# A change to a kernel

A Trainium2 kernel in Tile for eight cores. Each change is traced through the code before it is run; then its result is given, and at the end why.

## The inputs

From the reference program:

~~~python
D_MODEL = 1024
BATCH = 1
SEQ = 1024
DEPTH = 2
N_MIXERS = 2
N_POOL_LAYERS = (DEPTH + 1) // 2
N_MLSTM_LAYERS = DEPTH // 2
POOL_WINDOWS = (2, 4, 8, 16)
N_POOL_GROUPS = len(POOL_WINDOWS)
POOL_GROUP_DIM = D_MODEL // N_POOL_GROUPS
N_HEADS = 4
DV = D_MODEL // N_HEADS
DQK = DV // 2
CHUNK = 64
QK_W = N_HEADS * DQK
V_W = N_HEADS * DV
MLSTM_IN_W = 2 * QK_W + 2 * V_W + 2 * N_HEADS
D_FF = int(math.ceil(8 * D_MODEL / 3 / 256) * 256)
EPS = 1e-6
kernel_name = "hybrid_pool_mlstm_swiglu_trunk"
_drawn_inputs = setup_float32
def setup_float32(seed: int = 0) -> dict:
    key = jax.random.key(0)
    ks = jax.random.split(key, 16)
    f32 = jnp.float32
    nrm = lambda k, shape, s: jax.random.normal(k, shape, f32) * s
    fgate_bias = jnp.linspace(3.0, 6.0, N_HEADS, dtype=f32)
    gate_bias = jnp.concatenate([
        nrm(ks[6], (N_MLSTM_LAYERS, N_HEADS), 0.1),
        fgate_bias[None, :] + nrm(ks[7], (N_MLSTM_LAYERS, N_HEADS), 0.1)], axis=-1)
    return {
        "x": nrm(ks[0], (BATCH, SEQ, D_MODEL), 1.0),
        "pool_norm": 1.0 + nrm(ks[1], (N_POOL_LAYERS, D_MODEL), 0.02),
        "pool_w": nrm(ks[2], (N_POOL_LAYERS, N_POOL_GROUPS, POOL_GROUP_DIM, POOL_GROUP_DIM), POOL_GROUP_DIM ** -0.5),
        "pool_scale": 0.5 + nrm(ks[3], (N_POOL_LAYERS, D_MODEL), 0.05),
        "mlstm_norm": 1.0 + nrm(ks[4], (N_MLSTM_LAYERS, D_MODEL), 0.02),
        "mlstm_w_in": nrm(ks[5], (N_MLSTM_LAYERS, D_MODEL, MLSTM_IN_W), D_MODEL ** -0.5),
        "mlstm_gate_bias": gate_bias,
        "mlstm_head_norm": 1.0 + nrm(ks[8], (N_MLSTM_LAYERS, V_W), 0.02),
        "mlstm_w_out": nrm(ks[9], (N_MLSTM_LAYERS, V_W, D_MODEL), V_W ** -0.5),
        "ffn_norm": 1.0 + nrm(ks[10], (DEPTH, D_MODEL), 0.02),
        "ffn_w_in": nrm(ks[11], (DEPTH, D_MODEL, 2 * D_FF), D_MODEL ** -0.5),
        "ffn_w_out": nrm(ks[12], (DEPTH, D_FF, D_MODEL), D_FF ** -0.5),
        "final_norm": 1.0 + nrm(ks[13], (D_MODEL,), 0.02),
    }
def setup_float32(seed=0):
    import zlib
    import numpy as np
    out = dict(_drawn_inputs(seed))
    spreads = {}
    factors = {'pool_norm': 4.416, 'mlstm_norm': 3.206, 'mlstm_head_norm': 6.903, 'final_norm': 2.741}
    for name, (base, spread) in spreads.items():
        noise = np.random.default_rng([zlib.crc32(name.encode()), seed]).standard_normal(out[name].shape)
        drawn = base * np.exp(spread * noise) if base else spread * noise
        out[name] = __import__('jax').numpy.asarray(drawn.astype(out[name].dtype))
    for name, factor in factors.items():
        out[name] = (out[name] * factor).astype(out[name].dtype)
    return out
def setup_inputs():
    return {k: jnp.asarray(v).astype(jnp.bfloat16) for k, v in setup_float32(0).items()}
~~~

## The kernel

This version passes the check below. Parts that the changes do not touch are left out, as marked.

~~~python
import numpy as np
import ml_dtypes
import concourse.bass as bass
from concourse import mybir
from concourse.libnrt import (
    PhysicalAddress,
    get_dma_mask_from_physical,
    logical_to_physical_core_id,
)
F32 = mybir.dt.float32
BF16 = mybir.dt.bfloat16
ACTF = mybir.ActivationFunctionType
# ... lines 13 to 15 left out
D = 1024
KB = 8
T = 256
DFF = 2816
FH = DFF // 2
NF = FH // 128
# ... lines 22 to 33 left out
def _band_tables():
    band = np.zeros((4, 128, 4, 144), np.float32)
    band1 = np.zeros((128, 4, 128), np.float32)
# ... lines 37 to 66 left out
def kernel(tc, ins, outs):
# ... lines 68 to 71 left out
    pr = pid // 2
# ... lines 73 to 80 left out
    band1_d = nc.inline_tensor(band1_np.astype(bft).reshape(128, 4 * 128), name="bandd")
# ... lines 82 to 86 left out
    with ExitStack() as es:
        es.enter_context(tc.manual_schedule(engines={mybir.EngineType.PE, mybir.EngineType.Activation, mybir.EngineType.DVE}))
        const = es.enter_context(tc.tile_pool(name="const", bufs=1))
        wpool = es.enter_context(tc.tile_pool(name="wts", bufs=1))
        act_p = es.enter_context(tc.tile_pool(name="acts", bufs=1))
        work = es.enter_context(tc.tile_pool(name="work", bufs=3))
        ps = es.enter_context(tc.tile_pool(name="psum", bufs=1, space=bass.MemoryType.PSUM))
        def bank(dt=F32):
            return ps.tile([128, 512 if dt == F32 else 1024], dt, name="bank", tag="bank", bufs=8)
        SYNC = mybir.DependencyInfo(mybir.DependencyClass.Sync, mybir.DependencyReason.DATA)
        x = ins["x"]
        identb = const.tile([128, 128], BF16, name="identb")
        xh = act_p.tile([16, D], BF16, name="xh", tag="vt")
        xb = act_p.tile([128, 2, D], BF16, name="xb", tag="og")
        band = act_p.tile([128, 4, 144], BF16, name="band", tag="gT")
        band1 = act_p.tile([128, 4, 128], BF16, name="band1", tag="kw")
# ... lines 103 to 126 stand in the diff
            depth = depth_now[0]
            inst = nc.sync.dma_start(dst, src)
            if len(loads) >= depth:
                tc.add_manual_dep(inst.ins, loads[-depth].ins.name, SYNC, reason="few loads in flight")
            loads.append(inst)
        w_in = ins["ffn_w_in"]
        w_out = ins["ffn_w_out"]
        wi = [[None] * 4 for _ in range(2)]
        wo = [[None] * 4 for _ in range(2)]
        def load_ffn(l, small_loads=None):
            for c, (b0, nb) in enumerate(CHUNKS):
                n = nb * 128
                tg = wpool.tile([128, KB, n], BF16, name=f"wg{l}{c}", tag=f"wg{c}")
                tu = wpool.tile([128, KB, n], BF16, name=f"wu{l}{c}", tag=f"wu{c}")
                for kh in range(2):
                    for t_, off in ((tg, 0), (tu, DFF)):
                        src = w_in[l, :, bass.ds(par * FH + (off + b0 * 128), n)].rearrange("(kb p) n -> p kb n", p=128)
# ... lines 144 to 147 left out
            for c, (b0, nb) in enumerate(CHUNKS):
                t_ = wpool.tile([128, nb, D], BF16, name=f"wo{l}{c}", tag=f"wo{c}")
# ... lines 150 to 154 left out
        wm = ins["mlstm_w_in"]
        wgt = wpool.tile([128, KB, 4], BF16, name="wgt")
        tabs = const.tile([128, 3, 128], F32, name="tabs")
        tri, maskbig, identf = tabs[:, 0, :], tabs[:, 1, :], tabs[:, 2, :]
        gb = const.tile([128, 4], BF16, name="gb")
        coef = const.tile([128, 16], F32, name="coef")
        gfin = const.tile([128, D], BF16, name="gfin")
        def cols(off, n):
            return wm[0, :, bass.ds(off, n)].rearrange("(kb p) n -> p kb n", p=128)
        def small_loads():
            nc.sync.dma_start(tabs[:], tab_d[:, :].rearrange("p (a t) -> p a t", a=3))
            nc.sync.dma_start(gb[:, 0:2], ins["mlstm_gate_bias"][0, bass.ds(par * 2, 2)].partition_broadcast(128))
# ... lines 167 to 173 stand in the diff
        wv, wog = wvo[:, :, 0:512], wvo[:, :, 512:1024]
        wmo = wpool.tile([128, 4, D], BF16, name="wmo")
        nc.sync.dma_start(wgt[:, :, 0:2], cols(par * 2 + 3072, 2))
        nc.sync.dma_start(wgt[:, :, 2:4], cols(par * 2 + 3076, 2))
        for kh in range(2):
            ks = slice(kh * 4, kh * 4 + 4)
# ... lines 180 to 182 left out
        for kh in range(2):
            ks = slice(kh * 4, kh * 4 + 4)
            wload(wog[:, ks], cols(par * 512 + 2048, 512)[:, ks])
        wmo_src = ins["mlstm_w_out"][0].rearrange("(b p) d -> p b d", p=128)
        for kh in range(2):
            wload(wmo[:, kh * 2 : kh * 2 + 2], wmo_src[:, kh * 2 : kh * 2 + 2])
        load_ffn(1)
        nc.sync.dma_start(gfin[:], ins["final_norm"][:].partition_broadcast(128))
        nc.scalar.preload_act_table_set(LNEXP)
        ones1 = const.tile([128, 128], BF16, name="ones1")
        nc.vector.memset(ones1[:], 1.0)
        wrm = const.tile([128, 512], BF16, name="wrm")
        nc.vector.memset(wrm[:], 0.0)
        ssq = const.tile([128, 4], F32, name="ssq")
        nc.vector.memset(ssq[:], 1.0)
        epsb = const.tile([128, 1], F32, name="epsb")
        nc.vector.memset(epsb[:], EPS)
        lneps = const.tile([128, 1], F32, name="lneps")
        nc.vector.memset(lneps[:], float(np.log(EPS)))
        ones_d = const.tile([128, 128], BF16, name="ones_d")
        nc.vector.memset(ones_d[:], 1.0 / D)
        ones_h = const.tile([128, 128], BF16, name="ones_h")
        nc.vector.memset(ones_h[:], 1.0 / 256)
        onesf = const.tile([128, 128], F32, name="onesf")
        nc.vector.memset(onesf[:], 1.0)
        zer = const.tile([128, 128], F32, name="zer")
        nc.vector.memset(zer[:], 0.0)
        def keep_warm(n):
# ... lines 211 to 217 stand in the diff
        rs = const.tile([128, 4], F32, name="rs")
        def ssq_split(src, np_, c):
            nc.scalar.activation(junk[0][0:np_, :], src[:, 0:512], ACTF.Square, accum_out=ssq[0:np_, c : c + 1])
            nc.vector.scalar_tensor_tensor(
                junk[1][0:np_, :], src[:, 512:D], 1.0, src[:, 512:D], op0=ALU.mult, op1=ALU.mult, accum_out=ssv[0:np_, c : c + 1]
            )
        def rstd_small(dst, src):
            nc.scalar.activation(dst, src, ACTF.Ln, scale=1.0 / D, bias=epsb[:])
            nc.scalar.activation(dst, dst, ACTF.Exp, scale=-0.5)
        def transposes(b):
            xp = bank(BF16)
# ... lines 229 to 277 stand in the diff
            nc.scalar.activation(sq, src, ACTF.Square)
            return sq
        def norm_mm(sqp, sqs, n0, n1):
            n = n1 - n0
            for jj in range(n):
                nc.tensor.matmul(sqp, lhsT=ones_d[:], rhs=sqs[:, jj, :], start=n0 + jj == 0, stop=n0 + jj == KB - 1)
        def rstd(sqp, n):
            rb = work.tile([128, n], F32, name="rb", tag=f"rb{n}", bufs=2)
            nc.scalar.activation(rb[:], sqp, ACTF.Ln, bias=epsb[:])
            nc.scalar.activation(rb[:], rb[:], ACTF.Exp, scale=-0.5)
            return rb
        def scale_h(xn, gv, rb, hs):
            for j in range(KB):
# ... lines 291 to 318 stand in the diff
                norm_mm(sqp[:, 0:128], r[dq], dq * 4, dq * 4 + 4)
            rb = rstd(sqp[:, 0:128], 128)
            scale_h(xn, gv, rb, HS[hf])
        xn0 = act_p.tile([128, KB, T], BF16, name="xn0", tag="xn")
        a0 = act_p.tile([128, NF, T], BF16, name="a0", tag="ffa")
        fblk = [(c, i) for c, (b0, nb) in enumerate(CHUNKS) for i in range(nb)]
        def ffn0_mm(gus, fs, hs, by_k):
            order = [(f, half, k) for f in fs for half in range(2) for k in range(KB)]
            if by_k:
                order = [(f, half, k) for k in range(KB) for f in fs for half in range(2)]
            n = hs.stop - hs.start
            for f, half, k in order:
                c, i = fblk[f]
                nc.tensor.matmul(
# ... lines 333 to 339 stand in the diff
        def ffn0_act(gu, f):
# ... lines 341 to 362 stand in the diff
        rcv = act_p.tile([128, 3, 520], BF16, name="rcv")
        scv = act_p.tile([128, 3, 4], F32, name="scv")
        def pair_send(cc, pieces):
            for arm in tc.SwitchCoreId([POOL], n=128):
                dst = arm.pa.phys ^ 1
                assert dst == logical_to_physical_core_id(arm.logical ^ 1, 0, trn_type="TRN2")
# ... lines 369 to 375 left out
        def quad_send(cc, src, dst, sem):
            for arm in tc.SwitchCoreId([POOL], n=128):
# ... lines 378 to 386 left out
                for k in range(3):
                    pa, _ = _bounce(arm.pa.phys, dsts[k])
                    transfers.append(
                        bass.RemoteDMATransfer(
                            dma_engine_mask=masks[k],
                            srcs=[src],
                            dsts=[bass.Dst(dst[:, k, :], rid=pa.rid, pnc=pa.pnc, write_sem=sem.sem)],
# ... lines 394 to 399 left out
        def out_half(mm, hf, hook1=None, hook2=None):
            hs = HS[hf]
            for dq in range(2):
                op = bank()
                for jj in range(4):
                    if dq == 1 and jj == 0 and hook1:
                        hook1()
                    if dq == 1 and jj == 2 and hook2:
                        hook2()
                    mm(dq * 4 + jj, op[:, jj * 128 : (jj + 1) * 128], hs)
                nc.scalar.copy(sb[:, hf, dq, :], op[:])
                hq = hT[:, dq * 4 : dq * 4 + 4, hs]
                nc.vector.tensor_tensor(hq, hq, op[:].rearrange("p (j t) -> p j t", j=4), op=ALU.add)
        def send_half(cc, rv, hf, sems):
            inc = pair_send(cc, [(rv[:, hf, dq, :], sb[:, hf, dq, :], sems[hf * 2 + dq]) for dq in range(2)])
            for dq in range(2):
                cc.wait_inc(sems[hf * 2 + dq], inc, acquire=[rv[:, hf, dq, :]])
        def recv_half(rv, hf):
            hs = HS[hf]
            r = []
            for dq in range(2):
                hq = hT[:, dq * 4 : dq * 4 + 4, hs]
                nc.vector.tensor_tensor(hq, hq, rv[:, hf, dq, :].rearrange("p (j t) -> p j t", j=4), op=ALU.add)
                r.append(square(hq, 4))
# ... lines 424 to 433 stand in the diff
            nc.scalar.preload_act_table_set(LNEXP)
            def mm_ffn0(j, o, hs):
                for c, (b0, nb) in enumerate(CHUNKS):
                    for i in range(nb):
                        f = b0 + i
                        nc.tensor.matmul(
                            o, lhsT=wo[0][c][:, i, j * 128 : (j + 1) * 128], rhs=a0[:, f, hs], start=f == 0, stop=f == NF - 1
                        )
            xm = act_p.tile([128, KB, T], BF16, name="xm", tag="xn")
            st = {}
            out_half(mm_ffn0, 0)
            send_half(cc, rv0, 0, cc.sems[0:4])
            out_half(
                mm_ffn0,
                1,
                lambda: st.update(r=recv_half(rv0, 0)),
                lambda: norm_half(st["r"], 0, xm, g_ml),
            )
            send_half(cc, rv0, 1, cc.sems[0:4])
# ... lines 453 to 458 left out
            qT = act_p.tile([128, 2, T], BF16, name="qT")
# ... lines 460 to 503 left out
            def proj_k(tb):
                o = proj_T(wk, 2, HS[tb])
                nc.vector.tensor_copy(kT[:, :, HS[tb]], o)
            def proj_q(tb):
                o = proj_T(wq, 2, HS[tb])
                nc.scalar.activation(qT[:, :, HS[tb]], o, ACTF.Copy, scale=float(128**-0.5))
            def gate_ln(tb):
                nc.scalar.activation(og[:, tb], og[:, tb], ACTF.Ln, bias=1.0)
                nc.scalar.activation(og[:, tb], og[:, tb], ACTF.Exp, scale=-1.0)
            def gate_hn(tb):
                for b in range(4):
                    nc.vector.tensor_scalar(og[:, tb, b, :], og[:, tb, b, :], hn[:, b : b + 1], None, op0=ALU.mult)
            def proj_o(tb):
                o = proj_T(wog, 4, HS[tb])
                nc.scalar.activation(og[:, tb], o, ACTF.Exp, scale=-1.0)
                gate_ln(tb)
                gate_hn(tb)
            gates_v(0)
            r1 = recv_half(rv0, 1)
            proj_k(0)
            cums(0)
# ... lines 525 to 530 stand in the diff
            cums(1)
            bcasts(1)
            sc = act_p.tile([128, 4], F32, name="sc")
            nc.vector.tensor_copy(sc[:, 2:4], Ml[:, :, T - 1])
            nc.vector.tensor_copy(sc[:, 0:2], Bb[:, :, T - 1])
            quad_send(cc, sc[:], scv[:], cc.sems[8])
            nam = work.tile([128, 2], F32, name="nam", bufs=1)
            nc.vector.tensor_scalar(nam[:], sc[:, 2:4], -1.0, None, op0=ALU.mult)
            wst = work.tile([128, 2, 2], F32, name="wst", bufs=1)
            for h in range(2):
                nc.scalar.activation(wst[:, :, h], atok[:, :, h], ACTF.Exp, bias=nam[:, h : h + 1])
            kw = act_p.tile([128, 2, 2, 128], BF16, name="kw", tag="kw")
            ktp = bank(BF16)
            for tb in range(2):
                for h in range(2):
                    i = tb * 2 + h
                    nc.tensor.transpose(ktp[:, i * 128 : (i + 1) * 128], kT[:, h, HS[tb]], identb[:])
            proj_q(1)
            op1 = proj_T(wog, 4, HS[1])
# ... lines 550 to 575 left out
            quad_send(cc, msg[:], rcv[:], cc.sems[9])
# ... lines 577 to 579 left out
            e4 = work.tile([128, 2, 4], F32, name="e4", bufs=1)
            pr4 = work.tile([128, 2, 4, 3], F32, name="pr4", bufs=1)
            nc.vector.tensor_tensor(
                pr4[:],
                coef[:, 0:12].rearrange("p (a b) -> p a b", a=4).unsqueeze(1).to_broadcast([128, 2, 4, 3]),
                btot.unsqueeze(2).to_broadcast([128, 2, 4, 3]),
                op=ALU.mult,
            )
            nc.vector.tensor_reduce(e4[:], pr4[:], axis=AX.X, op=ALU.add)
            nc.vector.tensor_tensor(e4[:, :, 0:3], e4[:, :, 0:3], amax, op=ALU.add)
            nc.vector.tensor_tensor(e4[:], e4[:], coef[:, 12:16].unsqueeze(1).to_broadcast([128, 2, 4]), op=ALU.add)
            mprev = work.tile([128, 2], F32, name="mprev", bufs=1)
            nc.vector.tensor_reduce(mprev[:], e4[:], axis=AX.X, op=ALU.max)
            nc.vector.tensor_tensor(e4[:], e4[:], mprev[:].unsqueeze(2).to_broadcast([128, 2, 4]), op=ALU.subtract)
            cf = work.tile([128, 2, 4], F32, name="cf", bufs=1)
            nc.scalar.activation(cf[:], e4[:], ACTF.Exp)
            dn = work.tile([128, 2, T], F32, name="dn", bufs=1)
            dp = work.tile([128, 2, T], F32, name="dp", bufs=1)
# ... lines 598 to 604 stand in the diff
            Ss = [bank(), bank()]
            def decay(hf):
                hs = HS[hf]
                for h in range(2):
                    nc.vector.tensor_scalar(dn[:, h, hs], Ml[:, h, hs], mprev[:, h : h + 1], 0.0, op0=ALU.subtract, op1=ALU.min)
                nc.scalar.activation(cM[:, :, hs], dn[:, :, hs], ACTF.Exp)
                for h in range(2):
                    nc.vector.tensor_scalar(dp[:, h, hs], Ml[:, h, hs], mprev[:, h : h + 1], 0.0, op0=ALU.subtract, op1=ALU.max)
                nc.scalar.activation(inter[:, :, hs], dp[:, :, hs], ACTF.Exp, scale=-1.0)
                nc.vector.tensor_tensor(qS[:, :, hs], qT[:, :, hs], cM[:, :, hs], op=ALU.mult)
                S = Ss[hf]
                nb = hf + 1
                for h in range(2):
# ... lines 618 to 624 stand in the diff
                else:
                    nc.vector.tensor_tensor(P0[:].rearrange("p h t -> p (h t)"), Ss[0][:, 0:256], A0[:].rearrange("p h t -> p (h t)"), op=ALU.mult)
            def emax(hf):
                hs = HS[hf]
# ... lines 629 to 644 stand in the diff
                for h in range(2):
                    ps_ = [P1[:, h, 0, :], P1[:, h, 1, :]] if hf else [P0[:, h, :]]
                    for dv in range(2):
                        o = num[:, (h * 2 + dv) * 128 : (h * 2 + dv + 1) * 128]
                        for tb, p_ in enumerate(ps_):
                            nc.tensor.matmul(
                                o, lhsT=vt[:, tb, h * 256 + dv * 128 : h * 256 + (dv + 1) * 128], rhs=p_, start=h + dv + tb == 0, stop=False, skip_group_check=True
                            )
# ... lines 653 to 671 stand in the diff
                sqn = work.tile([128, 512], BF16, name="sqn", tag="sq", bufs=4)
                nc.scalar.activation(sqn[:], num[:], ACTF.Square)
                d2 = work.tile([128, 256], F32, name="d2", tag="d2", bufs=2)
                nc.scalar.activation(d2[:], den[:, 0:256], ACTF.Square, scale=float(EPS**0.5))
                for h in range(2):
                    for dv in range(2):
                        i = h * 2 + dv
                        nc.tensor.matmul(
                            den[:, 256 + h * 128 : 384 + h * 128], lhsT=ones_h[:], rhs=sqn[:, i * 128 : (i + 1) * 128], start=dv == 0, stop=dv == 1, skip_group_check=True
                        )
                return d2
            nos = [work.tile([128, 512], F32, name=f"no{i}", tag=("no", "dn")[i], bufs=1) for i in range(2)]
            def post_b(hf, num, den, d2):
                dv2 = d2[:].rearrange("p (h t) -> p h t", h=2)
                nc.vector.tensor_tensor(dv2, dv2, em[:, :, HS[hf]], op=ALU.max)
                nc.vector.tensor_tensor(d2[:], d2[:], den[:, 256:512], op=ALU.add)
                nc.scalar.activation(d2[:], d2[:], ACTF.Ln)
                nc.scalar.activation(d2[:], d2[:], ACTF.Exp, scale=-0.5)
                nc.vector.tensor_tensor(nos[hf][:], num[:], og[:, hf].rearrange("p b t -> p (b t)"), op=ALU.mult)
            def post_c(hf, d2):
                nc.vector.tensor_tensor(
                    gT[:, :, HS[hf]].rearrange("p (h v) t -> p h v t", h=2),
                    nos[hf][:].rearrange("p (h v t) -> p h v t", h=2, v=2),
                    d2[:].rearrange("p (h t) -> p h t", h=2).unsqueeze(2).to_broadcast([128, 2, 2, 128]),
# ... lines 696 to 723 stand in the diff
                gu = bank()
                n = min(2, NF - f0)
                for k in range(KB):
                    for f in range(f0, f0 + n):
                        c, i = fblk[f]
                        for half in range(2):
                            o = gu[:, half * 256 + (f - f0) * 128 : half * 256 + (f - f0 + 1) * 128]
                            nc.tensor.matmul(
                                o,
                                lhsT=wi[1][c][half][:, k, i * 128 : (i + 1) * 128],
                                rhs=xn1[:, k, HS[tb]],
                                start=k == 0 and half == 0 and f == f0,
                                stop=k == KB - 1,
                                skip_group_check=True,
                            )
                return gu, n
            def in_act(tb, f0, gu, n):
                sg = work.tile([128, T], F32, name="sg", tag="sg", bufs=2)
                nc.scalar.activation(sg[:, 0 : n * 128], gu[:, 0 : n * 128], ACTF.Silu)
                v = lambda ap: ap.rearrange("p (a t) -> p a t", a=n)
                nc.vector.tensor_tensor(a1[:, f0 : f0 + n, HS[tb]], v(gu[:, 256 : 256 + n * 128]), v(sg[:, 0 : n * 128]), op=ALU.mult)
            g0 = in_mm(0, 0)
            gate_hn(1)
            post_b(1, *nd1, d21)
            post_c(1, d21)
# ... lines 749 to 760 stand in the diff
        def out_mm(tb, half):
            fo = bank()
            hs = slice(half * 512, (half + 1) * 512)
            for jj in range(4):
                nc.tensor.matmul(
                    fo[:, jj * 128 : (jj + 1) * 128], lhsT=hb[:, half * 4 + jj, HS[tb]], rhs=identb[:], start=jj == 0, stop=False, skip_group_check=True
                )
            for f, (c, i) in enumerate(fblk):
                nc.tensor.matmul(
                    fo[:], lhsT=a1[:, f, HS[tb]], rhs=wo[1][c][:, i, hs], start=False, stop=f == NF - 1, skip_group_check=True
                )
            nc.scalar.copy(fsb[:, tb, hs], fo[:])
            return fo
        def own(t_, p_, *idx):
            return t_[(slice(64 * p_, 64 * p_ + 64),) + idx]
        def fsend(cc, tb, sems):
            pieces = []
            for half in range(2):
                hs = slice(half * 512, (half + 1) * 512)
                pieces.append((lambda p_, hs=hs: own(frv, 1 - p_, tb, hs), lambda p_, hs=hs: own(fsb, 1 - p_, tb, hs), sems[half]))
            inc = pair_send(cc, pieces)
            for half in range(2):
                cc.wait_inc(sems[half], inc, acquire=[frv[:, tb, half * 512 : (half + 1) * 512]])
# ... lines 784 to 789 left out
        def fnorm(tb):
# ... lines 791 to 795 left out
            nc.scalar.activation(yo[:, 640:D], fin[tb][:, 640:D], ACTF.Copy, scale=fs)
            return yo
        def gather(cc, tb, yo, sems):
            for arm in tc.SwitchCoreId([POOL], n=512):
# ... lines 800 to 806 left out
                cc.remote_dma(
                    own(gat, r % 2, r // 2, tb, slice(0, D)), own(yo, r % 2, slice(0, D)), remote_sem=sems[r // 2], pid=pa.pnc, routing_id=pa.rid, dma_engine_mask=m
                )
                if r == 0:
                    for s in range(4):
                        cc.wait_inc(sems[s], 16, acquire=[gat[:, s, tb, :]])
            for s in range(4):
# ... lines 814 to 829 stand in the diff
                g_ = in_mm(1, f0)
                if n_ in (1, 2):
                    fadd(0, n_ - 1, fo[n_ - 1])
                in_act(1, f0, *g_)
            nc.scalar.preload_act_table_set(LNEXP)
            yo = fnorm(0)
            gather(cc, 0, yo, cc.sems[4:8])
            fo = [out_mm(1, half) for half in range(2)]
            fsend(cc, 1, cc.sems[2:4])
            for half in range(2):
                fadd(1, half, fo[half])
            yo = fnorm(1)
            gather(cc, 1, yo, cc.sems[8:12])
~~~

## The check

Each version is built for the chip and then run in the instruction-level simulator with its race detector on. The run must end, and the outputs must be finite and agree with the reference within bounds. A version can fail by a data race, a semaphore race, a deadlock, NaN or inf, wrong values, a read of memory that it has not written, or a refusal by the build. The simulator fills memory that was never written with NaN and refuses most reads of bytes that still belong to an earlier tile. Tile gives a tile its slot at its first write; tiles of one tag take their slots in the order in which the code first writes them, while other ready work may be reordered; a deadlock over slots is found when the kernel is built.

## Change 1, to the kernel above

~~~diff
--- before.py
+++ after.py
@@ -103,24 +103,25 @@
         bandh = const.tile([16, 4, 16], BF16, name="bandh")
         vrow = const.tile([44, 128], BF16, name="vrow")
         pw = wpool.tile([128, 4, 2, 256], BF16, name="pw", tag="pw")
-        vsrc = (("pool_norm", 0, 8), ("pool_scale", 0, 8), ("ffn_norm", 0, 8), ("mlstm_norm", 0, 8), ("ffn_norm", 1, 8), ("mlstm_head_norm", 0, 4))
+        vsrc = (("pool_norm", 0, 8), ("pool_norm", 0, 8), ("ffn_norm", 0, 8), ("mlstm_norm", 0, 8), ("ffn_norm", 1, 8), ("mlstm_head_norm", 0, 4))
         def vload(eng, i):
             nm, li, n = vsrc[i]
             eng.dma_start(vrow[i * 8 : i * 8 + n, :], ins[nm][li, :].rearrange("(r c) -> r c", c=128))
         pws = ins["pool_w"][0].rearrange("g (cb p) d -> p g cb d", p=128)
+        sbc = act_p.tile([128, D], BF16, name="sbc", tag="fsb")
         nc.sync.dma_start(xb[:, 0, :], x[0, bass.ds(pr * T, 128), :])
         nc.scalar.dma_start(xh[:], x[0, bass.ds((pr * T + (D - 16)) % D, 16), :])
+        nc.sync.dma_start(xb[:, 1, :], x[0, bass.ds(pr * T + 128, 128), :])
         nc.scalar.dma_start(identb[:], ident_d[:, :])
+        vload(nc.sync, 0)
         nc.scalar.dma_start(band[:], band_d[bass.ds(pr, 1), :, :].rearrange("o s (g t) -> s (o g) t", g=4))
-        vload(nc.sync, 0)
-        vload(nc.sync, 1)
         nc.sync.dma_start(bandh[:], halo_d[bass.ds(pr, 1), :, :].rearrange("o s (g t) -> s (o g) t", g=4))
-        nc.sync.dma_start(xb[:, 1, :], x[0, bass.ds(pr * T + 128, 128), :])
         for i in range(2, 6):
             vload(nc.sync, i)
+        nc.sync.dma_start(band1[:], band1_d[:, :].rearrange("s (g t) -> s g t", g=4))
+        nc.sync.dma_start(sbc[:], ins["pool_scale"][0, :].partition_broadcast(128))
         for i in range(2):
             nc.sync.dma_start(pw[:, i * 2 : i * 2 + 2], pws[:, i * 2 : i * 2 + 2])
-        nc.sync.dma_start(band1[:], band1_d[:, :].rearrange("s (g t) -> s g t", g=4))
         loads = []
         depth_now = [4]
         def wload(dst, src):
@@ -167,7 +168,7 @@
             nc.sync.dma_start(gb[:, 2:4], ins["mlstm_gate_bias"][0, bass.ds(par * 2 + 4, 2)].partition_broadcast(128))
             nc.sync.dma_start(coef[:], coef_d[bass.ds(pr, 1), :].flatten().partition_broadcast(128))
         load_ffn(0, small_loads)
-        depth_now[0] = 2
+        depth_now[0] = 3
         wk = wpool.tile([128, KB, 256], BF16, name="wk")
         wq = wpool.tile([128, KB, 256], BF16, name="wq")
         wvo = wpool.tile([128, KB, 1024], BF16, name="wvo", tag="wvo")
@@ -211,7 +212,7 @@
             wps = bank()
             for _ in range(n):
                 nc.tensor.matmul(wps[:], lhsT=ones1[:], rhs=wrm[:], start=True, stop=True)
-        keep_warm(9)
+        keep_warm(14)
         junk = [act_p.tile([128, 512], BF16, name=f"junk{i}", tag=("yo", "yo1")[i]) for i in range(2)]
         ssv = const.tile([128, 4], F32, name="ssv")
         nc.vector.memset(ssv[:], 1.0)
@@ -229,49 +230,44 @@
             for j in range(KB):
                 nc.tensor.transpose(xp[:, j * 128 : (j + 1) * 128], xb[:, b, j * 128 : (j + 1) * 128], identb[:])
             return xp
+        vps = bank(BF16)
+        nc.tensor.transpose(vps[:, 0:44], vrow[:], identb[0:44, 0:44])
+        keep_warm(6)
         ssq_split(xb[:, 0, :], 128, 0)
         ssq_split(xh[:], 16, 1)
-        nc.vector.tensor_tensor(ssq[:, 0:2], ssq[:, 0:2], ssv[:, 0:2], op=ALU.add)
-        rstd_small(rs[:, 0:2], ssq[:, 0:2])
-        xps = [transposes(0)]
-        keep_warm(5)
+        ssq_split(xb[:, 1, :], 128, 2)
+        nc.vector.tensor_tensor(ssq[:, 0:3], ssq[:, 0:3], ssv[:, 0:3], op=ALU.add)
+        rstd_small(rs[:, 0:3], ssq[:, 0:3])
         vec = const.tile([128, 44], F32, name="vec")
-        g_pool, s_pool, g_ml, g_f = vec[:, 0:8], vec[:, 8:16], vec[:, 24:32], (vec[:, 16:24], vec[:, 32:40])
+        g_pool, g_ml, g_f = vec[:, 0:8], vec[:, 24:32], (vec[:, 16:24], vec[:, 32:40])
         hn = vec[:, 40:44]
+        nc.vector.tensor_copy(vec[:], vps[:, 0:44])
         bs0 = act_p.tile([128, 4, 144], BF16, name="bs0", tag="qI")
         bs1 = const.tile([128, 4, 128], BF16, name="bs1")
         bsh = const.tile([16, 4, 16], BF16, name="bsh")
         nc.vector.tensor_scalar(bs0[:], band[:], rs[:, 0:1], None, op0=ALU.mult)
         nc.vector.tensor_scalar(bsh[:], bandh[:], rs[0:16, 1:2], None, op0=ALU.mult)
-        xT = act_p.tile([128, KB, T], BF16, name="xT", tag="fin")
+        nc.vector.tensor_scalar(bs1[:], band1[:], rs[:, 2:3], None, op0=ALU.mult)
+        pws_ = wpool.tile([128, 4, 2, 256], BF16, name="pws", tag="wmo")
         HS = (slice(0, 128), slice(128, 256))
         ALLT = slice(0, T)
-        def xT_copy(b):
-            nc.scalar.copy(xT[:, :, HS[b]], xps[b][:].rearrange("p (j t) -> p j t", j=KB))
         hT = act_p.tile([128, KB, T], F32, name="hT")
         pooled = act_p.tile([128, KB, T], BF16, name="pooled", tag="sb")
-        def pool_band(hf):
-            hs = HS[hf]
-            pps = [bank(), bank()]
-            for q in range(2):
-                for jj in range(4):
-                    j = q * 4 + jj
-                    g = j // 2
-                    o = pps[q][:, jj * 128 : (jj + 1) * 128]
-                    js = slice(j * 128, (j + 1) * 128)
-                    bsd = bs1[:, g, :] if hf else bs0[:, g, 0:128]
-                    nc.tensor.matmul(o, lhsT=xb[:, hf, js], rhs=bsd, start=True, stop=False, skip_group_check=True)
-                    if hf:
-                        nc.tensor.matmul(o[:, 0:16], lhsT=xb[:, 0, js], rhs=bs0[:, g, 128:144], start=False, stop=True, skip_group_check=True)
-                    else:
-                        nc.tensor.matmul(o[:, 0:16], lhsT=xh[:, js], rhs=bsh[:, g, :], start=False, stop=True, skip_group_check=True)
-            if hf == 0:
-                vps = bank(BF16)
-                nc.tensor.transpose(vps[:, 0:44], vrow[:], identb[0:44, 0:44])
-                nc.vector.tensor_copy(vec[:], vps[:, 0:44])
-            for jj in range(4):
-                nc.scalar.activation(pooled[:, jj, hs], pps[0][:, jj * 128 : (jj + 1) * 128], ACTF.Copy, scale=g_pool[:, jj : jj + 1])
-                nc.vector.tensor_scalar(pooled[:, 4 + jj, hs], pps[1][:, jj * 128 : (jj + 1) * 128], g_pool[:, 4 + jj : 5 + jj], None, op0=ALU.mult)
+        def pool_band(g):
+            pp = bank()
+            for cb in range(2):
+                j = g * 2 + cb
+                o = pp[:, cb * T : (cb + 1) * T]
+                js = slice(j * 128, (j + 1) * 128)
+                nc.tensor.matmul(o[:, 0:144], lhsT=xb[:, 0, js], rhs=bs0[:, g, :], start=True, stop=False, skip_group_check=True)
+                nc.tensor.matmul(o[:, 128:256], lhsT=xb[:, 1, js], rhs=bs1[:, g, :], start=False, stop=False, skip_group_check=True)
+                nc.tensor.matmul(o[:, 0:16], lhsT=xh[:, js], rhs=bsh[:, g, :], start=False, stop=True, skip_group_check=True)
+            for cb in range(2):
+                j = g * 2 + cb
+                if g % 2:
+                    nc.vector.tensor_scalar(pooled[:, j, :], pp[:, cb * T : (cb + 1) * T], g_pool[:, j : j + 1], None, op0=ALU.mult)
+                else:
+                    nc.scalar.activation(pooled[:, j, :], pp[:, cb * T : (cb + 1) * T], ACTF.Copy, scale=g_pool[:, j : j + 1])
         def square(src, n):
             sq = work.tile([128, 512], BF16, name="sq", tag="sq", bufs=4)
             sq = sq[:].rearrange("p (j t) -> p j t", j=n)
@@ -291,28 +287,31 @@
                 nc.vector.scalar_tensor_tensor(
                     xn[:, j, hs], hT[:, j, hs], gv[:, j : j + 1], rb[:], op0=ALU.mult, op1=ALU.mult
                 )
-        def pool_mix(hf):
-            hs = HS[hf]
-            r = []
-            for q in range(2):
-                yp = bank()
-                for jj in range(4):
-                    g, db = q * 2 + jj // 2, jj % 2
-                    for cb in range(2):
-                        nc.tensor.matmul(
-                            yp[:, jj * 128 : (jj + 1) * 128],
-                            lhsT=pw[:, g, cb, db * 128 : (db + 1) * 128],
-                            rhs=pooled[:, g * 2 + cb, hs],
-                            start=cb == 0,
-                            stop=cb == 1,
-                        )
-                for jj in range(4):
-                    j = q * 4 + jj
-                    nc.vector.scalar_tensor_tensor(
-                        hT[:, j, hs], yp[:, jj * 128 : (jj + 1) * 128], s_pool[:, j : j + 1], xT[:, j, hs], op0=ALU.mult, op1=ALU.add
+        sqs = []
+        def pool_mix(g):
+            yp = bank()
+            for db in range(2):
+                j = g * 2 + db
+                o = yp[:, db * T : (db + 1) * T]
+                for cb in range(2):
+                    nc.tensor.matmul(
+                        o, lhsT=pws_[:, g, cb, db * 128 : (db + 1) * 128], rhs=pooled[:, g * 2 + cb, :], start=cb == 0, stop=False, skip_group_check=True
                     )
-                r.append(square(hT[:, q * 4 : q * 4 + 4, hs], 4))
-            return r
+                for b in range(2):
+                    nc.tensor.matmul(
+                        o[:, HS[b]], lhsT=xb[:, b, j * 128 : (j + 1) * 128], rhs=identb[:], start=False, stop=b == 1, skip_group_check=True
+                    )
+            hq = hT[:, g * 2 : g * 2 + 2, :]
+            yv = yp[:].rearrange("p (j t) -> p j t", j=2)
+            sq = work.tile([128, 512], BF16, name="sq", tag="sq", bufs=4)
+            sqv = sq[:].rearrange("p (j t) -> p j t", j=2)
+            if g % 2 == 0:
+                nc.vector.tensor_copy(hq, yv)
+                nc.vector.tensor_tensor(sqv, hq, hq, op=ALU.mult)
+            else:
+                nc.scalar.copy(hq, yv)
+                nc.scalar.activation(sqv, yv, ACTF.Square)
+            sqs.append(sqv)
         def norm_half(r, hf, xn, gv):
             sqp = bank()
             for dq in range(2):
@@ -333,7 +332,7 @@
                     gus[f][:, half * T + hs.start : half * T + hs.stop],
                     lhsT=wi[0][c][half][:, k, i * 128 : (i + 1) * 128],
                     rhs=xn0[:, k, hs],
-                    start=k == 0 and half == 0 if by_k else k == 0,
+                    start=k == 0 and (half == 0 or not by_k),
                     stop=k == KB - 1,
                     skip_group_check=True,
                 )
@@ -341,22 +340,22 @@
             sg = work.tile([128, T], F32, name="sg", tag="sg", bufs=2)
             nc.scalar.activation(sg[:], gu[:, 0:T], ACTF.Silu)
             nc.vector.tensor_tensor(a0[:, f, :], gu[:, T : 2 * T], sg[:], op=ALU.mult)
-        xT_copy(0)
-        pool_band(0)
-        ssq_split(xb[:, 1, :], 128, 2)
-        nc.vector.tensor_tensor(ssq[:, 2:3], ssq[:, 2:3], ssv[:, 2:3], op=ALU.add)
-        rstd_small(rs[:, 2:3], ssq[:, 2:3])
-        nc.vector.tensor_scalar(bs1[:], band1[:], rs[:, 2:3], None, op0=ALU.mult)
-        ra = pool_mix(0)
-        xps.append(transposes(1))
-        pool_band(1)
-        norm_half(ra, 0, xn0, g_f[0])
-        xT_copy(1)
-        gus = {f: bank() for f in range(5)}
-        ffn0_mm(gus, (0, 1), HS[0], True)
-        rb_ = pool_mix(1)
-        ffn0_mm(gus, (2, 3, 4), HS[0], False)
-        norm_half(rb_, 1, xn0, g_f[0])
+        for g in range(4):
+            nc.vector.tensor_tensor(
+                pws_[:, g], pw[:, g], sbc[:, g * 256 : (g + 1) * 256].unsqueeze(1).to_broadcast([128, 2, 256]), op=ALU.mult
+            )
+            pool_band(g)
+            if g:
+                pool_mix(g - 1)
+        pool_mix(3)
+        keep_warm(3)
+        sqp0 = bank()
+        for g in range(4):
+            norm_mm(sqp0[:, 0:T], sqs[g], g * 2, g * 2 + 2)
+        keep_warm(4)
+        rb0 = rstd(sqp0[:, 0:T], T)
+        scale_h(xn0, g_f[0], rb0, ALLT)
+        gus = {}
         sb = act_p.tile([128, 2, 2, 512], BF16, name="sb", tag="sb")
         rv0 = act_p.tile([128, 2, 2, 512], BF16, name="rv0", tag="rv0")
         rv1 = act_p.tile([128, 2, 2, 512], BF16, name="rv1", tag="rv1")
@@ -424,10 +423,12 @@
             return r
         shared = [rv0[:], rv1[:], rcv[:], scv[:]]
         with tc.collective(replica_groups=GROUPS, shared_outs=shared, sems=10, alternate_barrier_sems=True) as cc:
-            ffn0_mm(gus, (0, 1, 2, 3, 4), HS[1], False)
-            for f in range(5):
+            for f in range(2):
+                gus[f] = bank()
+            ffn0_mm(gus, (0, 1), ALLT, True)
+            for f in range(2):
                 ffn0_act(gus[f], f)
-            for f in range(5, NF):
+            for f in range(2, NF):
                 gus[f] = bank()
                 ffn0_mm(gus, (f,), ALLT, False)
                 ffn0_act(gus[f], f)
@@ -525,6 +526,8 @@
             proj_q(0)
             bcasts(0)
             norm_half(r1, 1, xm, g_ml)
+            frv = act_p.tile([128, 2, D], BF16, name="frv", tag="rv0")
+            nc.vector.memset(frv[:], 0.0)
             proj_o(0)
             gates_v(1)
             proj_k(1)
@@ -598,7 +601,7 @@
             cM = act_p.tile([128, 2, T], BF16, name="cM")
             inter = act_p.tile([128, 2, T], BF16, name="inter")
             em = work.tile([128, 2, T], F32, name="em", bufs=1)
-            qI = act_p.tile([128, 2, T], BF16, name="qI", tag="qI")
+            qI = act_p.tile([128, 2, 3, T], BF16, name="qI", tag="qI")
             qS = act_p.tile([128, 2, T], BF16, name="qS")
             P0 = act_p.tile([128, 2, 128], BF16, name="P0")
             P1 = act_p.tile([128, 2, 2, 128], BF16, name="P1")
@@ -618,7 +621,6 @@
                     for tb in range(nb):
                         i = h * nb + tb
                         nc.tensor.matmul(S[:, i * 128 : (i + 1) * 128], lhsT=kT[:, h, HS[tb]], rhs=qS[:, h, hs], start=True, stop=True)
-                nc.vector.tensor_tensor(qI[:, :, hs], qT[:, :, hs], inter[:, :, hs], op=ALU.mult)
             def weigh(hf):
                 if hf:
                     nc.vector.tensor_tensor(P1[:].rearrange("p h b t -> p (h b t)"), Ss[1][:], A1[:].rearrange("p h b t -> p (h b t)"), op=ALU.mult)
@@ -629,16 +631,17 @@
                 for h in range(2):
                     nc.vector.scalar_tensor_tensor(em[:, h, hs], Ml[:, h, hs], mprev[:, h : h + 1], Bb[:, h, hs], op0=ALU.max, op1=ALU.add)
                 nc.scalar.activation(em[:, :, hs], em[:, :, hs], ACTF.Exp, bias=lneps[:], scale=-2.0)
-            cacc = work.tile([128, 514], F32, name="cacc", bufs=1)
-            cpv = act_p.tile([128, 514], BF16, name="cpv")
-            hv = [slice(h * 257, h * 257 + 257) for h in range(2)]
+            def scale_q(hf):
+                for h in range(2):
+                    for k in range(3):
+                        nc.vector.scalar_tensor_tensor(
+                            qI[:, h, k, HS[hf]], qT[:, h, HS[hf]], cf[:, h, k : k + 1], inter[:, h, HS[hf]], op0=ALU.mult, op1=ALU.mult
+                        )
             decay(0)
-            for h in range(2):
-                nc.scalar.activation(cacc[:, hv[h]], rcv[:, 0, hv[h]], ACTF.Copy, scale=cf[:, h, 0:1])
             weigh(0)
-            for h in range(2):
-                nc.vector.scalar_tensor_tensor(cacc[:, hv[h]], rcv[:, 1, hv[h]], cf[:, h, 1:2], cacc[:, hv[h]], op0=ALU.mult, op1=ALU.add)
-                nc.vector.scalar_tensor_tensor(cpv[:, hv[h]], rcv[:, 2, hv[h]], cf[:, h, 2:3], cacc[:, hv[h]], op0=ALU.mult, op1=ALU.add)
+            scale_q(0)
+            emax(0)
+            decay(1)
             def numden(hf):
                 hs = HS[hf]
                 num, den = bank(), bank()
@@ -653,19 +656,20 @@
                     for tb, p_ in enumerate(ps_):
                         nc.tensor.matmul(den[:, h * 128 : (h + 1) * 128], lhsT=ones1[:], rhs=p_, start=h + tb == 0, stop=False, skip_group_check=True)
                 for h in range(2):
-                    for dv in range(2):
-                        o = num[:, (h * 2 + dv) * 128 : (h * 2 + dv + 1) * 128]
+                    for k in range(3):
+                        for dv in range(2):
+                            o = num[:, (h * 2 + dv) * 128 : (h * 2 + dv + 1) * 128]
+                            nc.tensor.matmul(
+                                o, lhsT=rcv[:, k, h * 257 + dv * 128 : h * 257 + (dv + 1) * 128], rhs=qI[:, h, k, hs], start=False, stop=k == 2, skip_group_check=True
+                            )
                         nc.tensor.matmul(
-                            o, lhsT=cpv[:, h * 257 + dv * 128 : h * 257 + (dv + 1) * 128], rhs=qI[:, h, hs], start=False, stop=True, skip_group_check=True
+                            den[:, h * 128 : (h + 1) * 128],
+                            lhsT=rcv[:, k, h * 257 + 256 : h * 257 + 257].to_broadcast([128, 128]),
+                            rhs=qI[:, h, k, hs],
+                            start=False,
+                            stop=k == 2,
+                            skip_group_check=True,
                         )
-                    nc.tensor.matmul(
-                        den[:, h * 128 : (h + 1) * 128],
-                        lhsT=cpv[:, h * 257 + 256 : h * 257 + 257].to_broadcast([128, 128]),
-                        rhs=qI[:, h, hs],
-                        start=False,
-                        stop=True,
-                        skip_group_check=True,
-                    )
                 return num, den
             gT = act_p.tile([128, 4, T], BF16, name="gT", tag="gT")
             def post_a(hf, num, den):
@@ -696,28 +700,28 @@
                     op=ALU.mult,
                 )
             nd0 = numden(0)
-            emax(0)
             keep_warm(3)
             d20 = post_a(0, *nd0)
-            decay(1)
+            keep_warm(8)
             post_b(0, *nd0, d20)
             weigh(1)
             post_c(0, d20)
-            keep_warm(6)
             def mm_ml(j, o, hs):
                 for b in range(4):
                     nc.tensor.matmul(o, lhsT=wmo[:, b, j * 128 : (j + 1) * 128], rhs=gT[:, b, hs], start=b == 0, stop=b == 3)
             xn1 = act_p.tile([128, KB, T], BF16, name="xn1", tag="xn")
             out_half(mm_ml, 0)
             send_half(cc, rv1, 0, cc.sems[4:8])
+            scale_q(1)
             nd1 = numden(1)
-            gate_ln(1)
             d21 = post_a(1, *nd1)
-            emax(1)
             r0 = recv_half(rv1, 0)
-            keep_warm(4)
+            keep_warm(3)
             norm_half(r0, 0, xn1, g_f[1])
             keep_warm(3)
+            gate_ln(1)
+            emax(1)
+            hb = wpool.tile([128, KB, T], BF16, name="hb", tag="pw")
             FS = list(range(0, NF, 2))
             a1 = act_p.tile([128, NF, T], BF16, name="a1", tag="ffa")
             def in_mm(tb, f0):
@@ -749,12 +753,10 @@
             g1 = in_mm(0, 2)
             out_half(mm_ml, 1)
             send_half(cc, rv1, 1, cc.sems[4:8])
+            nc.scalar.activation(hb[:, :, HS[0]], hT[:, :, HS[0]], ACTF.Copy, scale=0.5)
             in_act(0, 0, *g0)
             in_act(0, 2, *g1)
         gat = wpool.tile([128, 4, 2, D], BF16, name="gat", tag="wvo")
-        frv = act_p.tile([128, 2, D], BF16, name="frv", tag="rv0")
-        nc.vector.memset(frv[:], 0.0)
-        hb = act_p.tile([128, KB, T], BF16, name="hb", tag="rv1")
         fsb = act_p.tile([128, 2, D], BF16, name="fsb", tag="fsb")
         fin = [act_p.tile([128, D], F32, name=f"fin{i}", tag=("fin", "fin1")[i]) for i in range(2)]
         fss = work.tile([128, 4], F32, name="fss", bufs=1)
@@ -814,16 +816,15 @@
                 eng = nc.sync if s % 2 == 0 else nc.sync
                 eng.dma_start(out[0, (s * 2 + tb) * 128 : (s * 2 + tb + 1) * 128, :], gat[:, s, tb, :], cond=pid == 0)
         with tc.collective(replica_groups=GROUPS, shared_outs=[frv[:], gat[:]], sems=12, alternate_barrier_sems=True) as cc:
-            g2, g3 = in_mm(0, 4), in_mm(0, 6)
+            g2, g3, g4 = in_mm(0, 4), in_mm(0, 6), in_mm(0, 8)
             nc.scalar.preload_act_table_set(LNEXP)
             r1 = recv_half(rv1, 1)
             norm_half(r1, 1, xn1, g_f[1])
             in_act(0, 4, *g2)
             in_act(0, 6, *g3)
-            for f0 in FS[4:]:
-                in_act(0, f0, *in_mm(0, f0))
-                hs = HS[(f0 - 8) // 2]
-                nc.scalar.activation(hb[:, :, hs], hT[:, :, hs], ACTF.Copy, scale=0.5)
+            in_act(0, 8, *g4)
+            in_act(0, 10, *in_mm(0, 10))
+            nc.scalar.activation(hb[:, :, HS[1]], hT[:, :, HS[1]], ACTF.Copy, scale=0.5)
             fo = [out_mm(0, half) for half in range(2)]
             fsend(cc, 0, cc.sems[0:2])
             for n_, f0 in enumerate(FS):
~~~

### Trace

1. The hunks in order.
 - Loads: `vsrc[1]` becomes a second `pool_norm`; `vload(nc.sync, 1)` goes; `sbc` is added (tag `fsb`); `xb[:, 1, :]` and `band1` move.
 - `depth_now[0]` goes from 2 to 3; `keep_warm(9)` becomes 14.
 - Setup: `vps`/`vec` move earlier, `xT` and `s_pool` go, `pws_` is added in `wpool` (tag `wmo`), `pool_band(g)` uses one bank.
 - `pool_mix(g)` adds the residual on PE and fills `sqs`; the `start` expression is rewritten; a full-width norm uses `rb256`; FFN0 is regrouped.
 - `frv` (tag `rv0`) moves earlier; `qI` becomes [128, 2, 3, T]; `cacc` and `cpv` go; `scale_q` is added; `numden` reads `rcv`.
 - `emax`, `decay`, `gate_ln` move; `hb` takes tag `pw`; the last collective opens with three `in_mm`.

2. `vrow` is [44, 128]. With `vload(nc.sync, 0)` and `for i in range(2, 6)`, the rows written are 0–7, 16–23, 24–31, 32–39 and 40–43. Does anything write rows 8–15? The old text had `vload(nc.sync, 1)`; the diff removes it, and the range starts at 2. The changed `vsrc[1]` entry is never used by a printed call. Then `nc.tensor.transpose(vps[:, 0:44], vrow[:], identb[0:44, 0:44])` reads all 44 rows, so eight rows hold the NaN fill. `vec[:, 8:16]` has no named reader any more, but the transpose and `tensor_copy(vec[:], ...)` still read those values. This is a fault in the run, if the run is reached.

3. `sbc` is 1024 × 2 = 2048 B; `fsb` is 2 × 1024 × 2 = 4096 B. Which is written first? The DMA `sbc[:]` stands in the load block, and `fsb` is first written in `out_mm`. The last read of `sbc` is the multiply for g = 3, far before `out_mm`. The order is sound.

4. `pws_` is 4 × 2 × 256 × 2 = 4096 B and `wmo` is 4 × 1024 × 2 = 8192 B, so the size fits. The `wpool` has `bufs=1`, and `wmo = wpool.tile([128, 4, D], BF16, name="wmo")` gives no tag, so its tag is its own name, `wmo`. The two tiles share one slot. Which is written first in code order?
 - `wload(wmo[:, kh * 2 : kh * 2 + 2], ...)` for kh = 0, 1 stands in the load section, before `load_ffn(1)`.
 - The first write of `pws_` is in the `for g in range(4)` loop: `nc.vector.tensor_tensor(pws_[:, g], pw[:, g], sbc...)`, long after.
 So `wmo` takes the slot first, and `pws_` can only have it once `wmo` is released. The creation order is the same: `wmo` first.

5. When is `wmo` released? Its readers are the matmuls of `mm_ml`: `lhsT=wmo[:, b, j * 128 : ...]`, called by `out_half(mm_ml, 0)` and `out_half(mm_ml, 1)` in the mLSTM part. PE, ACT and DVE are in `manual_schedule`, so their order is that of the code. On DVE, the g = 0 write of `pws_` waits for that release, and every later DVE instruction stands behind it. On PE, `pool_mix(0)` reads `pws_[:, 0]`, and the `mm_ml` matmuls stand after it; their data also come through `hT`, `xn0`, FFN0 and `gT`. The cycle is: `pws_[:, 0]` waits for the last `mm_ml`; that waits for `pool_mix(0)`; that waits for `pws_[:, 0]`.

6. Could the scheduler let `pws_` go first, as the `nc.sync` DMA work is not manual? Reordering among ready work is allowed, but tiles of one tag are first written in the order of the code, so `wmo`'s DMA keeps its place. Could `wmo` be released between its DMA and its readers? A release depends on all accessors, and the `mm_ml` reads are accessors; its weights would otherwise be lost. The cycle stands on every schedule, and a slot deadlock is found at the build.

7. `hb` on tag `pw` is 8 × 256 × 2 = 4096 B, equal to `pw`. `pw` is written by the early DMAs and last read by the `pws_` multiply; `hb` is written after `send_half(cc, rv1, 1, ...)`. Order is right here, in contrast to step 4. `hb` HS[0] reads `hT` after `recv_half(rv1, 0)`, and HS[1] after `recv_half(rv1, 1)`; `out_mm(1, ...)` reads HS[1] later still.

8. PSUM in `pool_band`: for cb = 0 the first matmul has `start=True` on columns 0–143, the second adds on 128–143 and overwrites on 144–255, whose bits are clear. The PSUM page of the Trainium skill states exactly that: overwrite where the bit is clear, add where set. For cb = 1 the new start clears bits of the whole bank, but the first half has no further matmul. `pool_mix` likewise finishes db = 0 before db = 1 starts. No partial sum is lost.

9. `start=k == 0 and (half == 0 or not by_k)`: by_k true gives k == 0 and half == 0; false gives k == 0. Both match the old expression.

10. `sqs` holds four `sq` tiles at g = 0..3 with `bufs=4`; they are read by `norm_mm` before any later `square`. A fifth tile is not asked for in between, so this tag does not block.

11. `qI` is indexed `[:, h, k, HS[hf]]` with k = 0..2; `scale_q(0)` precedes `numden(0)` and `scale_q(1)` precedes `numden(1)`. `inter` of each half is written by its own `decay`. In `numden`, `rcv[:, k, h * 257 + 256]` reaches at most column 513 of 520. The sum over k replaces `cpv` with the same three weights. `qI` grows from a 1152 B slot (set by `bs0`) to 3072 B, `rb256` may add 2048 B, and `cacc` plus `cpv` give back 3084 B; the growth is about 0.9 KiB and the total cannot be formed.

12. `frv` takes `rv0`'s slot after `r1 = recv_half(rv0, 1)`, the last printed read of `rv0`. What the collective does with `shared` at its end is not printed, so nothing is rested on it.

13. Ranking. Step 2 gives a read of unwritten rows, met only in a run. Steps 4–6 give a slot cycle between `wmo` and `pws_`, certain on every schedule and met when the kernel is built. The forecast is a deadlock over the `wmo` slot, before the NaN rows can be read.

Verdict before the run: it deadlocks (chance of passing: 3 in 100).

### Result

The version deadlocked.

~~~text
concourse.bass_interp.DeadlockException: Deadlock detected!
Tile pws_301 (needed by I-306, InstTensorTensor from kernel.py::344) is waiting for a slot of tag 'wmo' of pool 'wts' (bufs=1); all of that tag's slots are held by wmo_189.
Tile wg10_200 (needed by I-202, InstDMACopy from kernel.py::129) is waiting for a slot of tag 'wg0' of pool 'wts' (bufs=1); all of that tag's slots are held by wg00_147.
If the tiles on a line above must be live at the same time, raise bufs= for their tag or give some of them another tag.
Core 0, ins I-203, InstDMACopy from kernel.py::129 deadlocked waiting for instruction I-202, InstDMACopy from kernel.py::129 to start in instruction I-203
Core 0, ins I-204, InstDMACopy from kernel.py::129 deadlocked waiting for instruction I-203, InstDMACopy from kernel.py::129 to start in instruction I-204
Core 0, ins I-210, InstDMACopy from kernel.py::129 deadlocked waiting for instruction I-209, InstDMACopy from concourse/kernel
~~~

## Trying a fix

Steps 4 to 6 found it: `pws_301`, needed by I-306, waits for tag `wmo`, held by `wmo_189`. Tag `fin`, 4096 B, lost its early tile `xT`, so `pws_` fits there without growth. Step 2's hidden fault, unwritten `vrow` rows 8–15, is mended too.

~~~diff
--- before.py
+++ after.py
@@ -117,5 +117,5 @@
         nc.scalar.dma_start(band[:], band_d[bass.ds(pr, 1), :, :].rearrange("o s (g t) -> s (o g) t", g=4))
         nc.sync.dma_start(bandh[:], halo_d[bass.ds(pr, 1), :, :].rearrange("o s (g t) -> s (o g) t", g=4))
-        for i in range(2, 6):
+        for i in range(1, 6):
             vload(nc.sync, i)
         nc.sync.dma_start(band1[:], band1_d[:, :].rearrange("s (g t) -> s g t", g=4))
@@ -249,5 +249,5 @@
         nc.vector.tensor_scalar(bsh[:], bandh[:], rs[0:16, 1:2], None, op0=ALU.mult)
         nc.vector.tensor_scalar(bs1[:], band1[:], rs[:, 2:3], None, op0=ALU.mult)
-        pws_ = wpool.tile([128, 4, 2, 256], BF16, name="pws", tag="wmo")
+        pws_ = act_p.tile([128, 4, 2, 256], BF16, name="pws", tag="fin")
         HS = (slice(0, 128), slice(128, 256))
         ALLT = slice(0, T)
~~~

`pws_` is first written and last read in the pool layer, before `fin0` is first written, so no cycle remains on `fin`. The second `pool_norm` load fills the eight rows. The risks are the roughly 0.9 KiB of growth in step 11, with no total at hand, and `frv` taking the slot of the shared `rv0` inside the first collective. The rest of the dataflow traces soundly. Chance of passing: 80 in 100.

The patched version passed the check.

The run confirms that the patched version builds and passes, so the slot cycle is cured; it was not run on a chip. `pws_` keeps its folding of the scale and costs no added order that the printed lines show. `range(1, 6)` brings back the one `vrow` load that the change dropped, now reading `pool_norm` only to fill the rows; no run tested that hunk alone. A tag of its own for `pws_` would also remove the cycle, at 4096 B more; whether that fits was not tried.

## Why change 1 failed

The rule, stated with the check, is that tiles of one tag are first written in code order. A tile without a tag takes its name, and `bufs=1` leaves one slot, so the later-written tile must wait for the earlier one's last reader and must not feed it. Before the change `wmo` had its slot to itself, and the scale was applied from `s_pool`, with no scaled copy of the weights.

A second fault stood behind it: the transpose reads rows 8 to 15 of `vrow`, which nothing wrote, and `tensor_copy(vec[:], ...)` then meets the simulator's NaN fill, even though no later line uses `vec[:, 8:16]`. `vload(nc.sync, 1)` had covered those rows of `vrow`.

On a chip. The build stops while the instructions are being ordered, so no program exists and nothing reaches a chip.

The trace in hindsight. The forecast was right, and by the right cause: steps 4 to 6 decided it, and they hold. The message settles the question of step 6: `pws_` did wait for `wmo`. Step 2's rows 8 to 15 of `vrow` were never read in the failing version, since the build stopped first; the patched version writes them with `range(1, 6)`, so no run shows what they alone would have done. Step 11 left the space total unformed and step 12 left the collective's end unprinted; the verdict used neither, and the patched version passed with both as the change has them.

To carry over. When a change gives a new tile the tag of an existing one and that tag has one slot (`bufs=1`), include tags that come from a name, and compare first writes in code order: the later-written tile must not feed anything that the earlier tile's last reader depends on, and its first write must not stand ahead of that reader, or of what the reader depends on, in an engine's fixed order.
